# One layer with spatial gating, retention and product-key expert retrieval

A Trainium2 kernel in raw Bass, and a series of changes to it. Each change is traced through the code, then its result is given.

`static_jobs` lays out one list of jobs that PE and Act walk in the same order and whose banks DVE's later parts look up in `BANK`; apart from the `expert` and `early` jobs, each job that passes a result through PSUM has a bank and a use number, and the semaphores `full` and `free` order the bank's writer and reader. Token tiles 0 and 1 are gathered: Pool fetches the chosen expert rows into rings of six, DVE forms 256 dot products with `product_row` and adds the weighted value rows 32 rows later with `add_row`, and Act supplies exponentials and gelu values once per unit of sixteen rows. Tiles 2 and 3 are dense: PE runs all experts in two rounds, from pairs that the sync queue streams through four `dring` slots, and DVE turns the chosen keys and gates into one-hot operands. DVE interleaves the choices, the gate work and the rows in one row loop. The buffer `work` serves in turn as scratch for `choose`, as `gateT` and as one-hot scratch.

## The inputs

The reference program's inputs, by name, type and shape:

~~~text
x: float32 [1, 512, 1024]
w_in: float32 [1, 1024, 3072]
sgu_ln_w: float32 [1, 512]
sgu_ln_b: float32 [1, 512]
sgu_w_s: float32 [1, 4, 128, 128]
sgu_b: float32 [1, 4, 128]
ret_decay_fwd: float32 [1, 4]
ret_decay_bwd: float32 [1, 4]
ret_gn_w: float32 [1, 512]
w_out: float32 [1, 1024, 1024]
ln1_w: float32 [1, 1024]
ln1_b: float32 [1, 1024]
peer_w_q: float32 [1, 1024, 2048]
peer_sub_keys: float32 [1, 8, 2, 128, 128]
peer_u: float32 [1, 16384, 1024]
peer_v: float32 [1, 16384, 1024]
ln2_w: float32 [1, 1024]
ln2_b: float32 [1, 1024]
~~~

## The kernel

This version passes the check below. Parts that the changes do not touch are left out, as marked.

~~~python
import numpy as np
import concourse.bass as bass
from concourse import mybir
from contextlib import ExitStack
P = 128
SEQ, D = 512, 1024
NT = SEQ // P
KC = D // P
GW = 512
HEADS = 4
PH, TOPK, NK = 8, 16, 128
RING = 6
TILE0 = 4
ZSTAT_ROW = 272
GATHERED = 2
GUNITS = GATHERED * PH
DENSE = (NT - GATHERED) * P
HALF = NK // 2
DPAIRS = 4
FILL = list(range(16, HALF)) + list(range(16))
ROWS = GUNITS * TOPK
GROUPS = DENSE // 8
LAG = 2 * TOPK
EARLY = 6
EARLY_STEP = 16 * EARLY // GROUPS
LATE = HALF // 2 - EARLY
ROUND_ROW = 80
FIRST_ROWS = 3
QUARTER = HALF // 2
TEAMS = DENSE // 16
SPREAD = ((1, 0), (1, 1))
def team_rows(r, s):
    first = {(0, 1): ROUND_ROW + 1, (1, 0): ROUND_ROW + 31, (1, 1): ROUND_ROW + 61}[r, s]
    return [first + m * 15 // 8 for m in range(TEAMS)]
def teams_after(n):
    return [(r, s, m) for r, s in SPREAD for m, row in enumerate(team_rows(r, s)) if row == n]
def products_after(n):
    return [k for k in range(HALF // 2) if n == team_rows(1, 1)[0] + (k + 2) * 15 // 8]
def sequence(r, n):
    if n < HALF:
        return n if r == 0 else HALF + n - 2 * LATE if n >= 2 * LATE else 2 * HALF + 2 * EARLY + n
    return 2 * HALF * r + n + (2 * EARLY if r == 0 else 0)
SEQUENCE = sorted((sequence(r, n), r, n) for r in range(2) for n in range(0, 2 * HALF, 2))
def chosen_before(n):
    units = []
    if n % TOPK == 2 and n // TOPK + 2 < GUNITS:
        units.append(n // TOPK + 2)
    if n >= 8 and (n - 8) % 3 == 0 and (n - 8) // 3 < DENSE // P * PH:
        units.append(GUNITS + (n - 8) // 3)
    return units
BATCH = 4
WIDE = 4
PAIRS = WIDE * TOPK + (TOPK - WIDE) * WIDE
HEAD_ORDER = list(range(TILE0, PH)) + list(range(TILE0))
ALPHA = 2.0 ** 0.25
EPS = 1e-5
SCALE = float(P) ** -0.5
STRIP = 2 * SEQ - P
NEG = -3.0e38
PIECES = 2
GATE_SCALE = 2.0 ** 14
GV, GU, GQ, GK, GRV, GG = range(6)
GROUP_COL = {GV: 512, GU: 0, GQ: 1024, GK: 1536, GRV: 2048, GG: 2560}
WRING = 4
WPART = 4
def static_jobs():
    jobs = []
    def add(kind, *arg, by):
        jobs.append((kind, arg, by))
    def split(g, *parts):
        for c in parts:
            jobs.append(("split", (g, c), None))
    def transposed(t):
        add("xT", t, 0, by="dve")
        add("xT", t, 1, by="dve")
    transposed(0)
    split(GV, 0)
    transposed(1)
    split(GV, 1, 2, 3)
    for t in range(NT):
        add("gv", t, by="act")
        if t + 2 < NT:
            transposed(t + 2)
        if t in (1, 2):
            split(GU, 2 * (t - 1), 2 * (t - 1) + 1)
    add("wsT", by="act")
    for q in range(4):
        add("keysT", q, by="dve")
    for c in range(4):
        add("gu", c, by="act")
        if c < 2:
            split(GQ, 2 * c, 2 * c + 1)
    for h in range(HEADS):
        add("mix", h, by="dve")
    for i in range(2 * NT):
        w, t = divmod(i, NT)
        add("qk", w, t, by="dve")
        if i:
            add("qkT", *divmod(i - 1, NT), by="act")
        if t in (1, 2):
            split(GK + w, 2 * t - 2, 2 * t - 1)
    for t in range(NT):
        add("rv", t, by="act")
        if t == 0:
            add("qkT", 1, NT - 1, by="act")
        if t < 2:
            split(GG, 2 * t, 2 * t + 1)
    def score(h):
        for m in range(NT):
            add("score", h, m, by="dve")
    score(0)
    add("rg", 0, by="act")
    score(1)
    add("rg", 1, by="act")
    add("read", 0, by="dve")
    add("rg", 2, by="act")
    add("rg", 3, by="act")
    score(2)
    add("read", 1, by="dve")
    score(3)
    jobs.append(("norm", (1,), None))
    add("read", 2, by="dve")
    add("read", 3, by="dve")
    jobs.append(("norm", (3,), None))
    add("outA", 0, 0, by="dve")
    add("outA", 0, 1, by="dve")
    for h in range(HEADS):
        add("rT", h, by="act")
    front = len(jobs)
    for kind, *arg in (("out", 0, 0), ("out", 0, 1), ("outA", 1, 0), ("hT", 0, 0), ("hT", 0, 1),
                       ("query0", 0), ("keys0", 0), ("query0", 1), ("keys0", 1), ("outA", 1, 1),
                       ("out", 1, 0), ("out", 1, 1), ("out", 2, 0), ("out", 2, 1), ("query0", 2), ("keys0", 2),
                       ("out", 3, 0), ("out", 3, 1), ("query0", 3), ("keys0", 3),
                       ("hT", 1, 0), ("hT", 1, 1), ("hT", 2, 0), ("hT", 2, 1), ("hT", 3, 0), ("hT", 3, 1)):
        add(kind, *arg, by="dve" if kind in ("out", "outA") else "act")
    for t in range(GATHERED):
        jobs.append(("scale", (t,), None))
    for n in range(PH):
        add("query", n, 0, by="act")
        if n:
            add("keys", n - 1, 0, by="act")
        add("query", n, 1, by="act")
        if n:
            add("keys", n - 1, 1, by="act")
    add("keys", PH - 1, 0, by="act")
    add("keys", PH - 1, 1, by="act")
    during = {(0, 2): 0, (0, 9): 1, (0, 20): 2, (0, 28): 3, (1, 5): 8, (1, 12): 9, (1, 21): 10}
    def dense_first_half(r):
        for n in range(LATE if r == 1 else HALF // 2):
            if r == 1 and n < TEAMS:
                add("team", 1, 1, n, by="act")
                if n + 1 < TEAMS:
                    jobs.append(("onehot", (1, n + 1), None))
            add("act", r, n, by="act" if r == 0 else "dve")
            if (r, n) in during:
                jobs.append(("gelu", (during[r, n],), None))
            if (r, n) == (0, 24):
                jobs.append(("gates", (), None))
            if (r, n) == (0, 29):
                add("selT", 0, by="act")
                add("selT", 1, by="act")
    def gate_round():
        waiting = []
        for n in range(GROUPS):
            jobs.append(("half", (n,), None))
            while waiting and waiting[0] <= EARLY_STEP * (n - 1):
                add("act", 1, LATE + waiting.pop(0) // 16 - 1, by="dve")
            add("gate", n, by="dve")
            jobs.append(("early", (n,), None))
            if EARLY_STEP * (n + 1) // 16 > EARLY_STEP * n // 16:
                waiting.append(EARLY_STEP * (n + 1) // 16 * 16)
        for done in waiting:
            add("act", 1, LATE + done // 16 - 1, by="dve")
    def dense_second_half(r, units):
        for u in units:
            jobs.append(("gelu", (u,), None))
        if r == 0:
            jobs.append(("onehot", (0, 0), None))
        for n in range(HALF):
            if r == 0 and n >= QUARTER + 1 and (n - QUARTER) % 2:
                m = (n - QUARTER) // 2
                add("team", 1, 0, m, by="act")
                jobs.append(("onehot", divmod(m + 1, TEAMS), None))
                if m in between:
                    jobs.append(("gelu", (between[m],), None))
            jobs.append(("expert", (r, n), None))
    between = {1: 6, 9: 7}
    dense_first_half(0)
    gate_round()
    dense_second_half(0, range(4, 6))
    dense_first_half(1)
    dense_second_half(1, range(11, GUNITS))
    placed, used, n_front, n_score, n_late = [], [0] * 8, 0, 0, 0
    scoring = late = False
    for i, (kind, arg, by) in enumerate(jobs):
        if kind in ("split", "norm", "scale", "gelu", "gates", "expert", "onehot", "half", "early"):
            placed.append((kind, arg, by, None, None))
            continue
        if kind == "out" and arg[0] < 2:
            b, n = next((b, n) for k, a, _, b, n in placed if k == "outA" and a == arg)
            placed.append((kind, arg, by, b, n))
            continue
        scoring = scoring or kind == "score"
        b = n_front % 8
        n_front += 1
        late = late or kind == "outA"
        if kind == "outA":
            b = 2 * arg[0] + arg[1]
        elif kind == "read":
            b = 4 + arg[0]
        elif kind == "gate":
            b = 4 + arg[0] % 2
        elif kind == "act" and arg[0] == 1 and arg[1] >= LATE:
            b = 6 + arg[1] % 2
        elif scoring and not late:
            b = n_score % 4
            n_score += 1
        elif late:
            b = 4 + n_late % 4
            n_late += 1
        placed.append((kind, arg, by, b, used[b]))
        used[b] += 1
    return placed, used, front
def layer(nc, x, w_in, sgu_ln_w, sgu_ln_b, sgu_w_s, sgu_b, decay_fwd, decay_bwd, gn_w, w_out, ln1_w, ln1_b,
          w_q, sub_keys, peer_u, peer_v, ln2_w, ln2_b, rope, u_pairs, v_pairs, out):
    f32, i32 = mybir.dt.float32, mybir.dt.int32
    u32 = mybir.dt.uint32
    f32r = mybir.dt.float32r
    bf16 = mybir.dt.bfloat16
    f16 = mybir.dt.float16
    ALU, ACT = mybir.AluOpType, mybir.ActivationFunctionType
    AX = mybir.AxisListType
    JOBS, USED, FRONT = static_jobs()
    BANK = {(kind,) + arg: (b, n) for kind, arg, _, b, n in JOBS}
    TEAM = [("team",) + rs + (m,) for rs in SPREAD for m in range(TEAMS)]
    TEAM0 = {rs: k * TEAMS for k, rs in enumerate(SPREAD)}
    ctx = ExitStack()
    with ctx:
        def sb(name, shape, dt=f32):
            return ctx.enter_context(nc.sbuf_tensor(name, shape, dt))
        def sem(name):
            return ctx.enter_context(nc.semaphore(name))
        def parts(name, shape):
            with nc.sbuf_tensor(name, shape, f32r) as view:
                return view
        wparts = parts("weight_parts", [P, WRING * KC * GW])[:, :].rearrange("p (s k n) -> p s k n", s=WRING, k=KC)
        big = sb("big", [P, 16 * D])
        wring = big[:, :].rearrange("p (s k n) -> p s k n", s=WRING, k=KC)
        rows = big[:, :].rearrange("p (s n) -> p s n", n=D)
        urow = [rows[:, s, :] for s in range(RING)]
        vrow = [rows[:, 8 + s, :] for s in range(RING)]
        xlo = parts("x_lo", [P, NT * D])[:, :].rearrange("p (t k n) -> p t k n", t=NT, k=KC)
        xh = sb("xh", [P, NT * D])
        spare_acts = sb("spare_acts", [P, 1024])
        xhi = parts("x_hi", [P, KC * SEQ])[:, :].rearrange("p (k n) -> p k n", k=KC)
        xT = sb("xT", [P, KC, SEQ])
        def w_lo(g):
            return wparts[:, 2 * (g % 2), :, :]
        def w_hi(g):
            return wparts[:, 2 * (g % 2) + 1, :, :]
        def w_full(g):
            return wring[:, 2 * (g % 2), :, :]
        prob1 = big[:, 0:2048].rearrange("p (m n) -> p m n", m=NT)
        rnorm = big[:, 2048:4096].rearrange("p (h n) -> p h n", h=HEADS)
        y = sb("y", [P, NT * D])
        strip = y[:, 0:HEADS * STRIP].rearrange("p (h n) -> p h n", h=HEADS)
        pool_mem = sb("pool_mem", [P, 20480])
        S = pool_mem[:, 0:8192]
        mix1 = pool_mem[:, 8192:12288]
        qk1 = pool_mem[:, 12288:16384]
        lnp = pool_mem[:, 16384:18432].rearrange("p (a n) -> p a n", a=2)
        keysT = pool_mem[:, 18432:20480].rearrange("p (q n) -> p q n", q=2 * PH)
        X = pool_mem[:, 4096:20480].rearrange("p (i n) -> p i n", i=HALF)
        lnp2 = S[:, 0:2048].rearrange("p (a n) -> p a n", a=2)
        S4 = S.rearrange("p (t q n) -> p t q n", t=NT, q=2 * PH)
        rv = S[:, 0:2048].rearrange("p (t n) -> p t n", t=NT)
        gate = S[:, 2048:4096].rearrange("p (t n) -> p t n", t=NT)
        keys_raw = S[:, 2048:4096].rearrange("p (q n) -> p q n", q=2 * PH)
        gains = S[:, 4096:6144].rearrange("p (g n) -> p g n", g=4)
        prob0 = S[:, 6144:8192].rearrange("p (m n) -> p m n", m=NT)
        ws_raw = S[:, 6144:6656].rearrange("p (h n) -> p h n", h=HEADS)
        tmp = S[:, 6144:8192].rearrange("p (m n) -> p m n", m=NT)
        prob = [prob0, prob1]
        mixT = mix1.rearrange("p (k n) -> p k n", k=KC)
        vln = mixT[:, 4:8, :]
        ahead, behind = (mix1[:, 2048 + 1024 * i:2048 + 1024 * i + STRIP] for i in range(2))
        acc_rows = [y[:, t * D:(t + 1) * D] for t in range(GATHERED)]
        qh0 = y[:, 2 * D:2 * D + 512].rearrange("p (s q n) -> p s q n", s=2, q=2)
        qh = mix1[:, D:3 * D].rearrange("p (s q n) -> p s q n", s=2, q=2)
        qkT = qk1.rearrange("p (a h n) -> p a h n", a=2, h=HEADS)
        wq = qk1.rearrange("p (s k n) -> p s k n", s=2, k=KC)
        wr = sb("wr", [P, 1024])
        wsT = wr[:, 0:512].rearrange("p (h n) -> p h n", h=HEADS)
        ropet = wr[:, 512:1024].rearrange("p (t a n) -> p t a n", t=NT, a=2)
        xT1 = xT[:, :, :].rearrange("p k n -> p (k n)")
        hT = xT1.rearrange("p (a k n) -> p a k n", a=2, k=KC)
        dring = [y[:, 2048:4096], big[:, 6 * D:8 * D], big[:, 14 * D:16 * D], xT1[:, 0:2048]]
        ohj = wr[:, :].bitcast(f16).rearrange("p (b q n t) -> p b q n t", b=2, q=2, t=4)
        lookd = wr[:, :].bitcast(bf16)
        ohi = sb("ohi", [P, 2, 2, PIECES, HALF, 4], f16)
        grid = sb("grid", [P, NK, 4], f16)
        table = sb("table", [P, TOPK, TOPK], bf16)
        work = sb("work", [P, 512])
        lookg = work[:, 0:256].bitcast(bf16)
        ohi16 = ohi[:].rearrange("p b q c n t -> p b (q c n t)").rearrange(
            "p b (q c n t) -> p b q c n t", q=4, c=PIECES, t=4)
        alpha_ident = ohi[:].rearrange("p b q c n t -> p (b q c n t)")[:, 0:2 * P].bitcast(f32)
        eq16 = work[:, 0:256].bitcast(f16).rearrange("p (q n t) -> p q n t", q=4, t=4)
        eqi = [work[:, 256 * k:256 * k + 256].bitcast(f16).rearrange("p (q n t) -> p q n t", q=2, t=4)
               for k in range(2)]
        ident = sb("ident", [P, P])
        zstat = sb("zstat", [P, 5, 2])
        zsum, zmean, zvar, zscale, zshift = (zstat[:, k, :] for k in range(5))
        zsq = [pool_mem[:, 4096 + a * D:4096 + (a + 1) * D] for a in range(2)]
        iota = sb("iota", [P, NK])
        dec = sb("dec", [P, 10, 2 * HEADS])
        st = sb("st", [P, 8, 6])
        mv = sb("mv", [P, 8, 2])
        nw = sb("nw", [P, 4, 8])
        top = sb("top", [P, 2, TOPK])
        topi = sb("topi", [P, BATCH + 1, 2, TOPK], u32)
        pos = sb("pos", [P, BATCH + 1, TOPK], u32)
        posab = sb("posab", [P, BATCH, 2, TOPK], u32)
        topb = sb("topb", [P, BATCH, 2, TOPK, 4], bf16)
        posb = sb("posb", [P, BATCH, 2, TOPK], bf16)
        pick = sb("pick", [P, 2, TOPK])
        best = sb("best", [P, GUNITS, TOPK])
        idx = sb("idx", [P, GUNITS, TOPK], i32)
        negmax = sb("negmax", [P, GUNITS])
        esum = sb("esum", [P, GUNITS])
        rsum = sb("rsum", [P, GUNITS])
        dots = sb("dots", [P, 4, TOPK])
        wgt = sb("wgt", [P, 2, TOPK])
        sel = sb("sel", [P, 2, 2, PH, TOPK])
        ohl = sel[:].rearrange("p a b h k -> p (a b h k)").bitcast(f16).rearrange("p (q n t) -> p q n t", q=2, t=4)
        gated = sb("gated", [P, 2 * PH, TOPK])
        minus_key = gated[:].rearrange("p u k -> p (u k)")
        dsum = sb("dsum", [P, 2 * PH])
        selT = sb("selT", [P, 2, DENSE], f16)
        pieces = sb("pieces", [P, DENSE // 4, PIECES, 4], f16)
        gateT = [work[:, 256:512], work[:, 0:256]]
        early_acts = [xh[:, GATHERED * D + 512 * k:GATHERED * D + 512 * k + 512] for k in range(4)] + [
            spare_acts[:, 512 * k:512 * k + 512] for k in range(EARLY - 4)]
        ps = ctx.enter_context(nc.psum_tensor("ps", [P, 8, 512], f32))
        acc = [ps[:, 2 * k:2 * k + 2, :].rearrange("p a n -> p (a n)") for k in range(2)]
        full = [sem(f"bank_full{b}") for b in range(8)]
        free = [sem(f"bank_free{b}") for b in range(8)]
        s_x = [sem(f"x_loaded{t}") for t in range(NT)]
        s_w = [[sem(f"weights_loaded{s}_{c}") for c in range(WPART)] for s in range(2)]
        s_whi, s_gvlo, s_wlo = sem("weights_hi_ready"), sem("weights_gv_lo_ready"), sem("weights_lo_ready")
        s_wo = [sem(f"w_out_loaded{s}") for s in range(2)]
        s_wdone = sem("weights_used")
        s_ws, s_keys, s_rope = sem("ws_loaded"), sem("keys_loaded"), sem("rope_loaded")
        s_gain, s_dec, s_ln = sem("gains_loaded"), sem("decay_loaded"), sem("ln_loaded")
        s_const = sem("constants_ready")
        s_xhi, s_xT = sem("xT_hi_ready"), sem("xT_ready")
        s_wsT, s_keysT = sem("wsT_ready"), sem("keysT_ready")
# ... lines 358 to 395 left out
        def w_low(engine, g, c):
            ks = slice(c * KC // WPART, (c + 1) * KC // WPART)
            return engine.tensor_tensor(w_lo(g)[:, ks, :], w_full(g)[:, ks, :], w_hi(g)[:, ks, :].bitcast(f32),
                                        ALU.subtract)
        block = ctx.enter_context(nc.Block())
        @block.sync
        def _(sp):
            def load_group(g, parts=range(WPART)):
                if g >= 2:
                    sp.wait_ge(s_wdone, g - 1)
                c0, n = GROUP_COL[g], KC // WPART
                for c in parts:
                    sp.dma_start(w_full(g)[:, c * n:(c + 1) * n, :], w_in3[:, c * n:(c + 1) * n, c0:c0 + GW]
                                 ).then_inc(s_w[g % 2][c], 16)
            def load_x(t):
                sp.dma_start(xh[:, t * D:(t + 1) * D], x[0, t * P:(t + 1) * P, :]).then_inc(s_x[t], 16)
# ... lines 412 to 442 left out
            def load_pair(p):
# ... lines 444 to 448 left out
                elif p == 3:
                    sp.wait_ge(s_wqd, TILE0 + PH)
                elif p >= DPAIRS:
                    _, r0, n0 = SEQUENCE[p - DPAIRS]
                    if n0 >= HALF:
                        sp.wait_ge(s_vblkd, r0 * HALF + n0 - HALF + 2)
                    else:
                        bank, used_ = BANK["act", r0, n0 // 2]
                        sp.wait_ge(full[bank], used_ + 1)
                if n < HALF:
                    src = u_pairs[(r * HALF + (FILL[n] if r == 0 else n)) // 2]
                else:
                    src = v_pairs[(r * HALF + n - HALF) // 2]
                sp.dma_start(dring[p % DPAIRS], src).then_inc(s_blk[p % DPAIRS], 16)
            for p in range(HALF + EARLY):
                load_pair(p)
            sp.wait_ge(s_best, PH)
            sp.dma_start(lnp2[:, 0, :], ln2_w[0].partition_broadcast(P)).then_inc(s_ln, 16)
            sp.dma_start(lnp2[:, 1, :], ln2_b[0].partition_broadcast(P)).then_inc(s_ln, 16)
            for p in range(HALF + EARLY, 2 * HALF):
                load_pair(p)
            for t in range(GATHERED, NT):
# ... lines 471 to 501 left out
            def gather_u(n):
                u, e = divmod(n, TOPK)
                if e == 0:
                    pool.wait_ge(s_idx, u + 1)
                if n >= RING:
                    pool.wait_ge(s_dot, n - RING + 1)
                nc.gpsimd.indirect_dma_start(urow[n % RING], None, peer_u2,
                                             bass.IndirectOffsetOnAxis(ap=idx[:, u, e:e + 1], axis=0)
                                             ).then_inc(s_u[n % RING], 16)
            def gather_v(n):
                u, e = divmod(n, TOPK)
                if n == 0:
                    pool.wait_ge(s_wdone, 8)
                if n >= RING:
                    pool.wait_ge(s_vadd, n - RING + 1)
                nc.gpsimd.indirect_dma_start(vrow[n % RING], None, peer_v2,
                                             bass.IndirectOffsetOnAxis(ap=idx[:, u, e:e + 1], axis=0)
                                             ).then_inc(s_v[n % RING], 16)
# ... lines 520 to 525 left out
        def _(act):
            A = nc.scalar
            def copy(dst, src):
                return A.activation(dst, src, ACT.Copy)
            def exps(u):
                act.wait_ge(s_best, u + 1)
                A.activation(best[:, u, :], best[:, u, :], ACT.Exp, bias=negmax[:, u:u + 1],
                             accum_out=esum[:, u:u + 1]).then_inc(s_exp, 1)
# ... lines 534 to 536 left out
            for kind, arg, by, b, n in JOBS:
# ... lines 538 to 556 left out
                if kind == "onehot":
# ... lines 558 to 564 left out
                    continue
                if kind == "gelu":
                    u = arg[0]
                    exps(u)
# ... lines 569 to 575 left out
                if kind == "split":
# ... lines 577 to 580 left out
                    continue
                if by != "act" and kind not in ("xT", "act"):
                    continue
                act.wait_ge(full[b], n + 1)
# ... lines 585 to 630 left out
                elif kind == "query":
                    n_, p = arg
                    t0 = 0 if HEAD_ORDER[n_] >= TILE0 else 1
                    copy(qh[:, n_ % 2, p, t0 * P:], bank[:, t0 * P:]).then_inc(free[b], 1)
                    A.drain().then_inc(s_qh, 1)
                elif kind == "keys":
                    n_, p = arg
                    h = HEAD_ORDER[n_]
                    t0 = 0 if h >= TILE0 else 1
                    copy(S4[:, t0:, 2 * h + p, :], bank4[:, t0:, :]).then_inc(free[b], 1)
                    A.drain().then_inc(s_sc, 1)
                elif kind == "act" and arg[0] == 0:
                    n_ = arg[1]
                    i = FILL[2 * n_]
                    if i == 0:
                        act.wait_ge(s_chosen, 2 * PH)
                    if i == 48:
                        act.wait_ge(s_h, 2 * NT)
# ... lines 649 to 695 left out
        def _(dve):
            V = nc.vector
            fence = V.drain
            def rstd(var, n, post=None):
# ... lines 700 to 711 left out
                for _ in range(3):
                    fence()
                    if n == 1:
                        V.scalar_tensor_tensor(a, r, neg_half, r, ALU.mult, ALU.mult)
                    else:
                        V.tensor_tensor(a, r, r, ALU.mult)
                        fence()
# ... lines 719 to 723 left out
            def layer_norm(z, w, b, done=None, known=0):
# ... lines 725 to 731 left out
                for i in range(n):
# ... lines 733 to 735 left out
                    last = V.scalar_tensor_tensor(z[:, c], z[:, c], r, b[:, c], ALU.mult, ALU.add)
                    if done is not None and i < n - 1:
                        last.then_inc(done, 1)
                return last
# ... lines 740 to 861 left out
            def residual(t, half):
                b, n = BANK["out", t, half]
                if half == 0:
                    dve.wait_ge(s_x[t], 32)
                dve.wait_ge(full[b], n + 1)
                z = xh[:, t * D + half * 512:t * D + half * 512 + 512]
                V.scalar_tensor_tensor(z, z, ALPHA, ps[:, b, :], ALU.mult, ALU.add).then_inc(free[b], 1)
            def first_norm(t, known=0):
                fence()
                layer_norm(xh[:, t * D:(t + 1) * D], lnp[:, 0, :], lnp[:, 1, :], s_h, known).then_inc(s_h, 1)
            def top16(src, values, index, spare):
                V.max(values[:, 0:8], src)
                fence()
                V.max_index(index[:, 0:8], values[:, 0:8], src)
                V.match_replace(spare, values[:, 0:8], src, NEG)
                fence()
                V.max(values[:, 8:16], spare)
                fence()
                V.max_index(index[:, 8:16], values[:, 8:16], spare)
            def choose(scores, values, slot, pruned):
                cand = work[:, 0:PAIRS if pruned else 256]
                spare = work[:, 256:512]
                for p in range(2):
                    top16(scores[:, p, :], top[:, p, :], topi[:, slot, p, :], spare[:, p * NK:(p + 1) * NK])
                fence()
                for a0, a1, width in ((0, WIDE, TOPK), (WIDE, TOPK, WIDE)) if pruned else ((0, TOPK, TOPK),):
                    c = a0 * TOPK
                    a = top[:, 0, a0:a1].unsqueeze(2).broadcast_to([P, a1 - a0, width])
# ... lines 890 to 892 left out
                fence()
                top16(cand, values, pos[:, slot, :], spare[:, 0:cand.shape[-1]])
                fence()
            def positions():
                p = posb[:, 0, :, :]
                V.tensor_scalar(posab[:, 0, 0, :], pos[:, BATCH, :], 4, None, ALU.logical_shift_right)
                V.tensor_scalar(posab[:, 0, 1, :], pos[:, BATCH, :], 15, None, ALU.bitwise_and)
                fence()
                V.tensor_copy(p, posab[:, 0])
# ... lines 902 to 935 left out
            def choose_gathered(u):
                t, h = divmod(u, PH)
                if t == 0 and h < TILE0:
                    dve.wait_ge(s_sc0, h + 1)
                elif t == 0:
                    dve.wait_ge(s_sc, 2 * (h - TILE0) + 2)
                else:
                    dve.wait_ge(s_sc, 2 * PH)
                choose(S4[:, t, 2 * h:2 * h + 2, :], best[:, u, :], BATCH, False)
                positions()
# ... lines 946 to 949 left out
            def choose_dense(n):
                i, a = divmod(n, 2)
                h = HEAD_ORDER[i]
                dve.wait_ge(s_sc, 2 * i + 2)
                choose(S4[:, GATHERED + a, 2 * h:2 * h + 2, :], gated[:, a * PH + h, :], n % BATCH, True)
                fence().then_inc(s_chosen, 1)
                if n % BATCH == BATCH - 1:
                    pruned_positions()
                    look_up(slice(0, BATCH), lookd,
                            lambda s: sel[:, s % 2, :, HEAD_ORDER[(n - BATCH + 1 + s) // 2], :])
            def dense_offsets():
                V.tensor_copy(dsum[:], gated[:, :, 0])
                fence()
                V.tensor_tensor(gated[:], gated[:], dsum[:].unsqueeze(2).broadcast_to([P, 2 * PH, TOPK]),
                                ALU.subtract).then_inc(s_off, 1)
            def dense_gates():
                dve.wait_ge(s_dexp, 1)
                V.tensor_reduce(dsum[:], gated[:], AX.X, ALU.add)
                fence()
                V.tensor_scalar(dsum[:], dsum[:], 1.0 / GATE_SCALE, None, ALU.mult)
                fence()
                V.reciprocal(dsum[:], dsum[:])
                fence()
                V.tensor_tensor(gated[:], gated[:], dsum[:].unsqueeze(2).broadcast_to([P, 2 * PH, TOPK]),
                                ALU.mult).then_inc(s_gates, 1)
            def product_row(n):
                u, e = divmod(n, TOPK)
                dve.wait_ge(s_u[n % RING], 16 * (1 + n // RING))
                V.tensor_tensor_reduce(out=urow[n % RING], in0=urow[n % RING],
                                       in1=xh[:, u // PH * D:(u // PH + 1) * D], scale=1.0, scalar=0.0,
                                       op0=ALU.mult, op1=ALU.add, accum_out=dots[:, u % 4, e:e + 1]).then_inc(s_dot, 1)
            def weights(u):
                dve.wait_ge(s_exp, u + 1)
                V.reciprocal(rsum[:, u:u + 1], esum[:, u:u + 1])
                fence()
                dve.wait_ge(s_gel, u + 1)
                V.scalar_tensor_tensor(wgt[:, u % 2, :], dots[:, u % 4, :], rsum[:, u:u + 1], best[:, u, :],
                                       ALU.mult, ALU.mult)
                fence()
            def add_row(n):
                u, e = divmod(n, TOPK)
                t = u // PH
                if n == 0:
                    dve.wait_ge(s_y, GATHERED)
                if e == 0:
                    weights(u)
                dve.wait_ge(s_v[n % RING], 16 * (1 + n // RING))
                V.scalar_tensor_tensor(acc_rows[t], vrow[n % RING], wgt[:, u % 2, e:e + 1], acc_rows[t],
                                       ALU.mult, ALU.add).then_inc(s_vadd, 1)
                fence()
            def both(part, width):
                return part.unsqueeze(1).broadcast_to([P, 2, width, 4])
            def spread(row, n, width):
                return selT[:, row, 8 * n:8 * n + 8].rearrange("p (q t) -> p q t", q=2).unsqueeze(2).broadcast_to(
                    [P, 2, width, 4])
            def first_key(n):
                V.tensor_tensor(eqi[n % 2], spread(0, n, HALF), both(grid[:, 0:HALF, :], HALF), ALU.is_equal)
            def gate_rows(n):
                if n + 1 < GROUPS:
                    first_key(n + 1)
                V.tensor_tensor(ohj[:, n % 2, 0:1], spread(1, n, NK)[:, 0:1], both(grid[:], NK)[:, 0:1], ALU.is_equal)
                V.tensor_tensor(ohi[:, n % 2].rearrange("p q c n t -> p q c (n t)"),
                                eqi[n % 2].rearrange("p q n t -> p q (n t)").unsqueeze(2).broadcast_to(
                                    [P, 2, PIECES, HALF * 4]),
                                pieces[:, 2 * n:2 * n + 2].rearrange("p q c t -> p (q c) t").unsqueeze(2).broadcast_to(
                                    [P, 2 * PIECES, HALF, 4]), ALU.mult)
                fence().then_inc(s_oh, 1)
# ... lines 1017 to 1033 left out
            def gate_pieces():
                for c in range(PIECES):
                    piece = pieces[:, :, c, :]
                    whole, rest = (gateT[k % 2].rearrange("p (g t) -> p g t", t=4) for k in (c, c + 1))
                    V.tensor_copy(piece, whole)
                    if c < PIECES - 1:
                        fence()
                        V.tensor_tensor(rest, whole, piece, ALU.subtract)
                    fence()
            def dense_weights(n):
                b, used_ = BANK["gate", n]
                dve.wait_ge(full[b], used_ + 1)
                if n == 0:
                    dve.wait_ge(s_act, 1)
                x3 = X[:, :, 8 * n:8 * n + 8]
                V.scalar_tensor_tensor(x3, ps[:, b, :].rearrange("p (t i) -> p i t", t=8), 1.0 / GATE_SCALE, x3,
                                       ALU.mult, ALU.mult).then_inc(free[b], 1)
            def gated_gelu(n):
                b, _ = BANK["act", 1, n]
                if n % TEAMS == 0:
                    dve.wait_ge(s_gx, n // TEAMS + 1)
                x3 = X[:, 2 * n:2 * n + 2, :]
                if n >= LATE:
                    dve.wait_ge(s_early, n - LATE + 1)
                    V.tensor_tensor(x3, early_acts[n - LATE].rearrange("p (i n) -> p i n", i=2), x3, ALU.mult
                                    ).then_inc(s_earlyd, 1)
                    return
                dve.wait_ge(s_gl, n + 1)
                V.tensor_tensor(x3, ps[:, b, :].rearrange("p (i n) -> p i n", i=2), x3, ALU.mult).then_inc(free[b], 1)
            def dense_scale():
                dve.wait_ge(s_zvar, 1)
                V.tensor_scalar(zvar[:], zvar[:], 1.0 / D, None, ALU.mult)
                r = rstd(zvar[:], 2)
                V.tensor_copy(zscale[:], r)
                V.tensor_tensor(zshift[:], zmean[:], r, ALU.mult)
                fence().then_inc(s_zstat, 1)
            def dense_outputs():
                for k in range(4):
                    dve.wait_ge(s_zn, k + 1)
                    z = xh[:, (2 * GATHERED + k) * 512:(2 * GATHERED + k + 1) * 512]
                    c = slice(k % 2 * 512, (k % 2 + 1) * 512)
                    V.tensor_tensor(z, z, lnp2[:, 0, c], ALU.mult)
                    fence()
                    V.tensor_tensor(z, z, lnp2[:, 1, c], ALU.add).then_inc(s_zout, 1)
            def finish(z):
                return layer_norm(z, lnp2[:, 0, :], lnp2[:, 1, :], s_ln2)
# ... lines 1080 to 1094 left out
            first_norm(2)
            for n in range(FIRST_ROWS):
                product_row(n)
            residual(3, 0)
            residual(3, 1)
            first_norm(3)
            for n in range(ROWS + LAG):
                for c in chosen_before(n) if n < ROWS else ():
                    if c < GUNITS:
                        choose_gathered(c)
                    else:
                        choose_dense(c - GUNITS)
                if n == 54:
                    dense_offsets()
                if n == 67:
                    dense_gates()
                if n == ROUND_ROW:
                    dve.wait_ge(s_selT, 2)
                    gate_pieces()
# ... lines 1114 to 1123 left out
                for k in products_after(n):
                    gated_gelu(k)
                if FIRST_ROWS <= n < ROWS:
                    product_row(n)
                if n >= LAG:
                    add_row(n - LAG)
                if n == ZSTAT_ROW:
                    dense_scale()
                if n == PH * TOPK + LAG:
                    dve.wait_ge(s_ln, 64)
                    finish(acc_rows[0]).then_inc(s_ln2, 1)
# ... lines 1135 to 1138 left out
        def _(pe):
            T = nc.tensor
            def product(dst, lhs, rhs, n):
                for i in range(n):
                    last = T.matmul(dst, lhs(i), rhs(i), start=(i == 0), stop=(i == n - 1))
                return last
            def project(dst, g, first, x_of, w_of, x_left=True):
                xs, ws = (lambda k: x_of(xhi4, k), lambda k: x_of(xlo, k)), (w_hi(g), w_lo(g))
                for n, (xp, wp) in enumerate(((0, 0), (1, 0), (0, 1))):
                    for k in range(KC):
                        if first and k % (KC // WPART) == 0 and n != 1:
# ... lines 1150 to 1152 left out
                            elif g == GV:
                                pe.wait_ge(s_gvlo, c + 1)
                            else:
                                pe.wait_ge(s_wlo, WPART * (g - 1) + c + 1)
                        a, b_ = xs[xp](k), w_of(ws[wp], k)
                        last = T.matmul(dst, *((a, b_) if x_left else (b_, a)),
                                        start=(n == 0 and k == 0), stop=(n == 2 and k == KC - 1))
                return last
            def project_tokens(dst, g, t):
                return project(dst, g, t == 0, lambda x_, k: x_[:, t, k, :], lambda w_, k: w_[:, k, :])
            def group(half):
                pe.wait_ge(s_wo[half], 16)
                return wring[:, 2 + half, :, :]
            xhi4 = xhi.rearrange("p k (t n) -> p t k n", t=NT)
            def block_of(r, n):
                pair, side = divmod(sequence(r, n), 2)
                pe.wait_ge(s_blk[pair % DPAIRS], 16 * (1 + pair // DPAIRS))
                return dring[pair % DPAIRS][:, side * D:(side + 1) * D]
            pe.wait_ge(s_const, 3)
            for kind, arg, by, b, n in JOBS:
                if kind in ("split", "norm", "scale", "gelu", "gates", "onehot", "half"):
                    continue
                if kind == "early":
                    for m in range(EARLY_STEP * arg[0], EARLY_STEP * (arg[0] + 1)):
# ... lines 1177 to 1180 left out
                        cols = block_of(1, 2 * n_ + q).rearrange("p (k n) -> p k n", k=KC)
                        last = T.matmul(ps[:, b, q * DENSE:(q + 1) * DENSE], cols[:, k, :], hT[:, 1, k, :],
                                        start=(k == 0), stop=(k == KC - 1))
                        if q == 1 and k == KC - 1:
# ... lines 1185 to 1188 left out
                if kind == "expert":
# ... lines 1190 to 1204 left out
                    continue
                if n and not (kind == "out" and arg[0] < 2):
                    pe.wait_ge(free[b], n)
                bank = ps[:, b, :]
# ... lines 1209 to 1253 left out
                elif kind in ("rv", "rg"):
                    t = arg[0]
                    last = project_tokens(bank, GRV if kind == "rv" else GG, t)
                    used = t == NT - 1
                elif kind == "score":
# ... lines 1259 to 1316 left out
                elif kind == "query":
                    i_, p = arg
                    n_ = TILE0 + i_
                    t0 = 0 if HEAD_ORDER[i_] >= TILE0 else 1
                    if p == 0:
                        pe.wait_ge(s_wq[n_ % 2], 16 * (n_ // 2 + 1))
# ... lines 1323 to 1328 left out
                elif kind == "keys":
                    i_, p = arg
                    h = HEAD_ORDER[i_]
                    pe.wait_ge(s_qh, 2 * i_ + p + 1)
                    for t in range(0 if h >= TILE0 else 1, NT):
                        last = T.matmul(bank4[:, t, :], qh[:, i_ % 2, p, t * P:(t + 1) * P],
                                        keysT[:, 2 * h + p, :], start=True, stop=True)
                elif kind == "act":
                    r, n_ = arg
                    for q in range(2):
                        cols = block_of(r, 2 * n_ + q).rearrange("p (k n) -> p k n", k=KC)
                        last = product(bank[:, q * DENSE:(q + 1) * DENSE], lambda k: cols[:, k, :],
                                       lambda k: hT[:, 1, k, :], KC)
                elif kind == "selT":
# ... lines 1343 to 1351 left out
                    T.transpose(bank4[:, 1, :], sel[:, a, 1].rearrange("p h k -> p (h k)"), ident[:])
                    last = T.transpose(bank4[:, 2, :], gated[:, a * PH:(a + 1) * PH, :].rearrange("p h k -> p (h k)"),
                                       ident[:])
                elif kind == "gate":
# ... lines 1356 to 1364 left out
                elif kind == "team":
                    r, s, m = arg
                    g = TEAM0[r, s] + m
                    for t in range(16):
                        hot = ohj[:, g % 2] if t < 8 else ohl
                        if t == 0:
                            pe.wait_ge(s_oh, GROUPS + g + 1)
# ... lines 1372 to 1387 left out
_INS = ["x", "w_in", "sgu_ln_w", "sgu_ln_b", "sgu_w_s", "sgu_b", "ret_decay_fwd", "ret_decay_bwd", "ret_gn_w",
        "w_out", "ln1_w", "ln1_b", "peer_w_q", "peer_sub_keys", "peer_u", "peer_v", "ln2_w", "ln2_b"]
def kernel(**inputs):
# ... lines 1391 to 1396 left out
    for name in _INS:
        a = _np.ascontiguousarray(inputs[name])
        arrays[f"in_{name}_dram"] = a
        args.append(nc.dram_tensor(f"in_{name}_dram", a.shape, _mybir.dt.from_np(a.dtype), kind="ExternalInput").ap())
# ... lines 1401 to 1406 left out
    args.append(nc.dram_tensor("rope_dram", table.shape, _mybir.dt.float32, kind="ExternalInput").ap())
    blocks = _np.ascontiguousarray(inputs["peer_u"][0].reshape(NK, NK, KC, P).transpose(0, 3, 2, 1))
    pairs = (blocks, inputs["peer_v"][0].reshape(NK, NK, D))
    for name, table in zip(("u_pairs_dram", "v_pairs_dram"), pairs):
        table = _np.ascontiguousarray(table.reshape(HALF, 2, P, D).transpose(0, 2, 1, 3).reshape(HALF, P, 2 * D))
        arrays[name] = table
        args.append(nc.dram_tensor(name, table.shape, _mybir.dt.float32, kind="ExternalInput").ap())
    out = nc.dram_tensor("out_dram", (1, SEQ, D), _mybir.dt.float32, kind="ExternalOutput").ap()
# ... lines 1415 to 1418 left out
~~~

## The check

Each version is built for the chip and then run in the instruction-level simulator with its race detector on. The run must end, and the outputs must be finite and agree with the reference within bounds. A version can fail by a data race (a PSUM bank conflict among them), a semaphore race, a deadlock, NaN or inf, wrong values, a read of memory that it has not written, or a refusal by the build. The simulator fills memory that was never written with NaN and refuses most reads of bytes that still belong to an earlier tile.

## Change 1, to the kernel above

~~~diff
--- before.py
+++ after.py
@@ -24,8 +24,10 @@
 EARLY = 6
 EARLY_STEP = 16 * EARLY // GROUPS
 LATE = HALF // 2 - EARLY
-ROUND_ROW = 80
+ROUND_ROW = 84
 FIRST_ROWS = 3
+CHOICES_ROW = 24
+LATER_CHOICES = {ROUND_ROW + 1: 7, ROUND_ROW + 6: 8, ROUND_ROW + 12: 9, ROUND_ROW + 18: 10, ROUND_ROW + 24: 11, ROUND_ROW + 90: 12}
 QUARTER = HALF // 2
 TEAMS = DENSE // 16
 SPREAD = ((1, 0), (1, 1))
@@ -42,11 +44,11 @@
     return 2 * HALF * r + n + (2 * EARLY if r == 0 else 0)
 SEQUENCE = sorted((sequence(r, n), r, n) for r in range(2) for n in range(0, 2 * HALF, 2))
 def chosen_before(n):
-    units = []
-    if n % TOPK == 2 and n // TOPK + 2 < GUNITS:
+    units = [LATER_CHOICES[n]] if n in LATER_CHOICES else []
+    if n % TOPK == 2 and n // TOPK + 2 < GUNITS and n // TOPK + 2 not in LATER_CHOICES.values():
         units.append(n // TOPK + 2)
-    if n >= 8 and (n - 8) % 3 == 0 and (n - 8) // 3 < DENSE // P * PH:
-        units.append(GUNITS + (n - 8) // 3)
+    if n >= CHOICES_ROW and (n - CHOICES_ROW) % 2 == 0 and (n - CHOICES_ROW) // 2 < DENSE // P * PH:
+        units.append(GUNITS + (n - CHOICES_ROW) // 2)
     return units
 BATCH = 4
 WIDE = 4
@@ -136,6 +138,8 @@
     for t in range(GATHERED):
         jobs.append(("scale", (t,), None))
     for n in range(PH):
+        if n == 4:
+            jobs.append(("gelu", (0,), None))
         add("query", n, 0, by="act")
         if n:
             add("keys", n - 1, 0, by="act")
@@ -144,7 +148,7 @@
             add("keys", n - 1, 1, by="act")
     add("keys", PH - 1, 0, by="act")
     add("keys", PH - 1, 1, by="act")
-    during = {(0, 2): 0, (0, 9): 1, (0, 20): 2, (0, 28): 3, (1, 5): 8, (1, 12): 9, (1, 21): 10}
+    during = {(0, 2): 1, (0, 12): 2, (0, 26): 3, (1, 5): 8, (1, 12): 9, (1, 21): 10}
     def dense_first_half(r):
         for n in range(LATE if r == 1 else HALF // 2):
             if r == 1 and n < TEAMS:
@@ -154,7 +158,7 @@
             add("act", r, n, by="act" if r == 0 else "dve")
             if (r, n) in during:
                 jobs.append(("gelu", (during[r, n],), None))
-            if (r, n) == (0, 24):
+            if (r, n) == (0, 21):
                 jobs.append(("gates", (), None))
             if (r, n) == (0, 29):
                 add("selT", 0, by="act")
~~~

The change moves ROUND_ROW to 84, runs dense choices every second row from row 24, reschedules choose_gathered for units 7 to 12, and issues gelu 0 and gates earlier. Two things are to be checked: whether DVE can bring s_dot to 16 without any s_sc count that Act posts after gelu 0, and whether no choice writes work while gateT awaits gate_pieces.

Iteration `n` of the query loop posts the keys of `n - 1`, so Act has passed six `A.drain().then_inc(s_sc, 1)` when it meets gelu 0 at `n == 4`. On DVE, `chosen_before` returns only unit 2 for rows 0 to 15, at row 2, and that choice waits `s_sc0`, which belongs to the earlier `keys0` jobs. Dense choices start at row 24. `gather_u` for unit 0 needs `s_idx` at 1 and earlier `s_dot` counts. DVE therefore brings `s_dot` to 16 with no later `s_sc` count.

`gateT[0]` is `work[:, 256:512]`, the `spare` of `choose`. It takes gates that `dense_gates` finishes at row 67, and `gate_pieces` reads it at row 84. The sixteen dense choices fill rows 24 to 54, the last ahead of `dense_offsets` in its row; unit 6 runs at row 66; unit 7 is barred from row 82 by `LATER_CHOICES.values()` and runs at row 85. No choice falls in rows 67 to 84. Units 8 to 13 follow in order at rows 90, 96, 102, 108, 174 and 178, each ahead of its first product row.

The gates job needs DVE at row 54. `weights(0)` at row 32 and `weights(1)` at row 48 are served by gelu 0 and 1, both ahead of it.

Verdict: it passes the check.

Result: the version passed the check.

## Change 2, on top of change 1

~~~diff
--- before.py
+++ after.py
@@ -138,8 +138,6 @@
     for t in range(GATHERED):
         jobs.append(("scale", (t,), None))
     for n in range(PH):
-        if n == 4:
-            jobs.append(("gelu", (0,), None))
         add("query", n, 0, by="act")
         if n:
             add("keys", n - 1, 0, by="act")
~~~

The change deletes the gelu job of unit 0 from the query loop and leaves the during table, which starts at unit 1, as it is. Two things are to be checked: whether best[:, 0, :] and esum[:, 0:1] hold the results of exps(0) when weights(0) reads them, and whether s_exp and s_gel reach u + 1 for every weights(u), the last unit included.

`exps(u)` writes `esum[:, u:u + 1]` and the exponentials in `best[:, u, :]`, and the `gelu` branch calls it with `u = arg[0]`. After the deletion `during` begins with `(0, 2): 1`, and the remaining gelu jobs carry units 2 to 15. No job carries unit 0. The first call is `exps(1)`, which writes column 1 and raises `s_exp` to 1.

At row 32 `add_row(0)` calls `weights(0)`. Its `dve.wait_ge(s_exp, u + 1)` asks for 1 and is released by the count of unit 1. The next instruction, `V.reciprocal(rsum[:, u:u + 1], esum[:, u:u + 1])`, reads column 0 of `esum`, which nothing has written; `best[:, 0, :]` still holds raw scores.

The counts hold a second fault. The gelu jobs ahead of the gate round, those of units 1, 2 and 3, leave `s_exp` at 3, while `weights(3)`, called by `add_row(48)` at row 80, waits for 4 and would never go on, since the next gelu job stands behind the gate round, which needs DVE at row 84. That wait stands 48 rows behind the read of column 0, so the read of unwritten `esum` is met first.

Verdict: it reads memory that it has not written, or goes out of bounds.

Result: the version read memory that it had not written, or went out of bounds.

~~~text
RuntimeError: Attempt to read data for sbuf tensor esum (id: 37) accessed memory that's uninitialized
~~~

## Change 3, on top of change 1

~~~diff
--- before.py
+++ after.py
@@ -21,11 +21,11 @@
 ROWS = GUNITS * TOPK
 GROUPS = DENSE // 8
 LAG = 2 * TOPK
-EARLY = 6
+EARLY = 4
 EARLY_STEP = 16 * EARLY // GROUPS
 LATE = HALF // 2 - EARLY
 ROUND_ROW = 84
-FIRST_ROWS = 3
+FIRST_ROWS = 9
 CHOICES_ROW = 24
 LATER_CHOICES = {ROUND_ROW + 1: 7, ROUND_ROW + 6: 8, ROUND_ROW + 12: 9, ROUND_ROW + 18: 10, ROUND_ROW + 24: 11, ROUND_ROW + 90: 12}
 QUARTER = HALF // 2
@@ -138,8 +138,6 @@
     for t in range(GATHERED):
         jobs.append(("scale", (t,), None))
     for n in range(PH):
-        if n == 4:
-            jobs.append(("gelu", (0,), None))
         add("query", n, 0, by="act")
         if n:
             add("keys", n - 1, 0, by="act")
@@ -148,7 +146,7 @@
             add("keys", n - 1, 1, by="act")
     add("keys", PH - 1, 0, by="act")
     add("keys", PH - 1, 1, by="act")
-    during = {(0, 2): 1, (0, 12): 2, (0, 26): 3, (1, 5): 8, (1, 12): 9, (1, 21): 10}
+    during = {(0, 2): 0, (0, 9): 1, (0, 20): 2, (0, 28): 3, (1, 5): 8, (1, 12): 9, (1, 21): 10}
     def dense_first_half(r):
         for n in range(LATE if r == 1 else HALF // 2):
             if r == 1 and n < TEAMS:
@@ -158,7 +156,7 @@
             add("act", r, n, by="act" if r == 0 else "dve")
             if (r, n) in during:
                 jobs.append(("gelu", (during[r, n],), None))
-            if (r, n) == (0, 21):
+            if (r, n) == (0, 24):
                 jobs.append(("gates", (), None))
             if (r, n) == (0, 29):
                 add("selT", 0, by="act")
~~~

The change lowers EARLY to 4, raises FIRST_ROWS to 9, and returns the first gelu jobs and gates to their former slots. Two things are to be checked: whether sequence, load_pair, gate_round and early_acts agree on the pairs and products for the new EARLY and LATE, and whether product_row 0 to 8 can finish before residual(3, 0) without a signal that depends on it.

With `EARLY = 4`, `EARLY_STEP` is 2 and `LATE` is 28. `sequence` gives 0 to 63 to round 0's first half, 64 to 71 to round 1's blocks 56 to 63, 72 to 135 to round 0's second half, 136 to 191 to round 1's blocks 0 to 55, and 192 to 255 to its second half. That is 128 pairs without a gap, and `range(HALF + EARLY)` ends at pair 67, the last of round 0. In `gate_round`, `waiting` receives 16, 32, 48 and 64, which become products 28 to 31. The 32 early jobs of 2 matmuls make sixteen per product. `early_acts` has four entries for `n - LATE` from 0 to 3.

Rows 0 to 8 belong to unit 0, so `gather_u` asks `s_idx` for 1. Rows 6, 7 and 8 ask `s_dot` for 1, 2 and 3, posted by `product_row` 0 to 2. They read `xh` columns of tile 0, while `residual(3, 0)` writes those of tile 3. No wait in `product_row` or `gather_u` leads back to it. The loop resumes at `FIRST_ROWS <= n`, so each row counts once. The gates job after product 24 needs DVE at row 54, and the gelu jobs of units 0 and 1, which rows 32 and 48 await, follow products 2 and 9.

Verdict: it passes the check.

Result: the version passed the check.

## Change 4, on top of change 1

~~~diff
--- before.py
+++ after.py
@@ -27,7 +27,7 @@
 ROUND_ROW = 84
 FIRST_ROWS = 3
 CHOICES_ROW = 24
-LATER_CHOICES = {ROUND_ROW + 1: 7, ROUND_ROW + 6: 8, ROUND_ROW + 12: 9, ROUND_ROW + 18: 10, ROUND_ROW + 24: 11, ROUND_ROW + 90: 12}
+EARLY_CHOICES = {ROUND_ROW + 4: 8, ROUND_ROW + 10: 9, ROUND_ROW + 17: 10, ROUND_ROW + 24: 11, ROUND_ROW + 94: 12}
 QUARTER = HALF // 2
 TEAMS = DENSE // 16
 SPREAD = ((1, 0), (1, 1))
@@ -44,8 +44,8 @@
     return 2 * HALF * r + n + (2 * EARLY if r == 0 else 0)
 SEQUENCE = sorted((sequence(r, n), r, n) for r in range(2) for n in range(0, 2 * HALF, 2))
 def chosen_before(n):
-    units = [LATER_CHOICES[n]] if n in LATER_CHOICES else []
-    if n % TOPK == 2 and n // TOPK + 2 < GUNITS and n // TOPK + 2 not in LATER_CHOICES.values():
+    units = [EARLY_CHOICES[n]] if n in EARLY_CHOICES else []
+    if n % TOPK == 2 and n // TOPK + 2 < GUNITS and n // TOPK + 2 not in EARLY_CHOICES.values():
         units.append(n // TOPK + 2)
     if n >= CHOICES_ROW and (n - CHOICES_ROW) % 2 == 0 and (n - CHOICES_ROW) // 2 < DENSE // P * PH:
         units.append(GUNITS + (n - CHOICES_ROW) // 2)
~~~

The change replaces LATER_CHOICES by EARLY_CHOICES, which leaves unit 7 to the regular rule at row 82 and shifts units 8, 9, 10 and 12 by a few rows. Two things are to be checked: whether row 178 handles units 12 and 13 in order with slot BATCH free for each, and whether choose_gathered(7) writes work only while gateT holds nothing that gate_pieces still needs.

Row 178 is `ROUND_ROW + 94`, so the list starts with unit 12, and the regular rule appends 178 // 16 + 2 = 13. DVE runs `choose_gathered(12)` and then `choose_gathered(13)`; `positions()` reads `pos[:, BATCH, :]` inside the call that filled it, and `best[:, u, :]` is separate for each unit. Their first rows are 192 and 208, so this place holds.

Unit 7 is not among `EARLY_CHOICES.values()`, and 82 // 16 + 2 = 7, so `choose_gathered(7)` runs at row 82. `dense_gates` finished `gated` at row 67, the selT jobs carry it into `gateT[0]`, which is `work[:, 256:512]`, and DVE first waits for `s_selT` at row 84. Nothing keeps the choice off the gates lying there.

`choose` takes the same columns as `spare`. With 256 candidates its last `top16` overwrites all of them, and `V.match_replace` leaves `NEG`, -3.0e38, in eight columns of every partition. At row 84 `V.tensor_copy(piece, whole)` turns `gateT[0]` into f16, whose range ends at 65504. Those eight values become minus infinity in `pieces`.

Verdict: it produces NaN or inf.

Result: the version produced NaN or inf.

~~~text
NonfiniteError: pieces has 1024 nonfinite elements, 3.125%
~~~
